# A change to a kernel

A Trainium2 kernel in Tile. Each change is traced through the code before it is run; then its result is given, and at the end why.

## The inputs

From the reference program:

~~~python
D_MODEL = 1024
BATCH = 1
SEQ = 512
DEPTH = 1
ROPE_THETA = 500000.0
POS_OFFSET_MAX = 4096
MLA_HEADS = 8
MLA_NOPE = 64
MLA_ROPE = 32
MLA_V = 64
Q_LORA = 256
KV_LORA = 128
ATTN_QBLOCK = 128
MOBA_HEADS = 8
MOBA_HD = 64
MOBA_ROT = MOBA_HD // 4
MOBA_BLOCK = 256
MOBA_TOPK = 3
MOBA_QCHUNK = 128
MIX_WIDTH = MLA_HEADS * MLA_V + MOBA_HEADS * MOBA_HD
IN_COLS = Q_LORA + KV_LORA + MLA_ROPE + 3 * MOBA_HEADS * MOBA_HD
N_EXPERTS = 32
MOE_TOPK = 4
D_FF = 1024
SWIGLU_LIMIT = 7.0
SWIGLU_ALPHA = 1.702
MOE_BLOCK = 128
DN_ALPHA = (2.0 * DEPTH) ** 0.25
DN_BETA = (8.0 * DEPTH) ** -0.25
kernel_name = 'hymba_mla_moba_gptoss_deepnorm'
~~~

The reference program's inputs, by name, type and shape:

~~~text
x: float32 [1, 512, 1024]
positions: int32 [1, 512]
w_in: float32 [1, 1024, 1952]
q_a_norm: float32 [1, 256]
w_q_b: float32 [1, 256, 768]
kv_a_norm: float32 [1, 128]
w_kv_b: float32 [1, 128, 1024]
w_o: float32 [1, 1024, 1024]
ln1_g: float32 [1, 1024]
ln1_b: float32 [1, 1024]
w_router: float32 [1, 1024, 32]
b_router: float32 [1, 32]
w_gate: float32 [1, 32, 1024, 1024]
b_gate: float32 [1, 32, 1024]
w_up: float32 [1, 32, 1024, 1024]
b_up: float32 [1, 32, 1024]
w_down: float32 [1, 32, 1024, 1024]
b_down: float32 [1, 32, 1024]
ln2_g: float32 [1, 1024]
ln2_b: float32 [1, 1024]
~~~

## The kernel

This version passes the check below. Parts that the changes do not touch are left out, as marked.

~~~python
import math
from contextlib import ExitStack
import numpy as np
import concourse.bass as bass
import concourse.tile as tile
from concourse import mybir
from concourse._compat import with_exitstack
F32 = mybir.dt.float32
F32R = mybir.dt.float32r
BF16 = mybir.dt.bfloat16
I32 = mybir.dt.int32
AF = mybir.ActivationFunctionType
ALU = mybir.AluOpType
AX = mybir.AxisListType
PSUM = bass.MemoryType.PSUM
DRAM = bass.MemoryType.DRAM
P = 128
T = 512
NT = T // P
D = 1024
KD = D // P
E = 32
FF = 1024
DN_ALPHA = 2.0 ** 0.25
NLARGE = 16
NFIX = 2
NEG = -1.0e30
NBMAX = 64
RANK_OF_STEP = [0, 1]
# ... lines 30 to 32 left out
LARGE = [r < NLARGE for r in RANK_OF_STEP]
_C = {}
def _const_array():
    cols = []
    def put(name, a):
        a = np.asarray(a, np.float32)
        off = sum(c.shape[1] for c in cols)
        _C[name] = (off, a.shape[1])
        cols.append(a)
    p = np.arange(P)
    put("ident", np.eye(P))
    put("iota", np.tile(np.arange(T)[None, :], (P, 1)))
    ia = (500000.0 ** (-np.arange(0, 32, 2) / 32.0)).astype(np.float32)
    ib = (500000.0 ** (-np.arange(0, 16, 2) / 16.0)).astype(np.float32)
    put("invrow", np.tile(np.concatenate([ia, ib])[None, :], (P, 1)))
# ... lines 48 to 55 left out
    put("keyrow", np.tile(key[None, :], (P, 1)))
# ... lines 57 to 64 left out
    put("seqrow", np.tile(seq[None, :], (P, 1)))
    put("iodup", np.tile(np.concatenate([np.arange(64)] * 2 + [np.arange(64, 96)] * 4)[None, :], (P, 1)))
    put("j64", np.tile((64.0 * np.arange(8))[None, :], (P, 1)))
    return np.ascontiguousarray(np.concatenate(cols, 1))
CONST = _const_array()
def _const_bf16():
    import ml_dtypes
    p = np.arange(P)
    a = np.concatenate([np.eye(P), np.where(p[None, :] <= p[:, None], 0.0, NEG), p[:, None] < p[None, :],
                        np.ones((P, P))], 1)
    return np.ascontiguousarray(a.astype(ml_dtypes.bfloat16))
CONSTB = _const_bf16()
@with_exitstack
def kernel_body(ctx: ExitStack, tc: tile.TileContext, a: dict, out: bass.AP, dbg=None):
    nc = tc.nc
    dbg = dbg or {}
    V, S, G, PE = nc.vector, nc.scalar, nc.gpsimd, nc.tensor
    cp = ctx.enter_context(tc.tile_pool(name="cp", bufs=1))
    ring = ctx.enter_context(tc.tile_pool(name="ring", bufs=8))
    dr = ctx.enter_context(tc.tile_pool(name="dr", bufs=1, space=DRAM))
    def rtile(name, dt=F32):
        return ring.tile([P, 4096], dt, tag="ring", name=name)
    NW = CONST.shape[1]
    x1d = dr.tile([T, D], F32, name="x1d")
    hxh, hxl = rtile("hxh", F32R), rtile("hxl", F32R)
    hq, hk, hwk, hpt, hwv, hat = (rtile(n) for n in ("hq", "hk", "hwk", "hpt", "hwv", "hat"))
    def k8(ap):
        return ap.rearrange("p (k t) -> p k t", k=KD)
# ... lines 93 to 100 left out
    cst = cp.tile([P, NW], F32, name="cst")
    def C(name):
        o, n = _C[name]
        return cst[:, o:o + n]
    post = cp.tile([P, NT], I32, name="post")
    gT = cp.tile([P, 3], F32, name="gT")
    cstb = cp.tile([P, 4, P], BF16, name="cstb")
    identb, cmaskb, ustrb, onesb = (cstb[:, i, :] for i in range(4))
    epst = cp.tile([P, 3], F32, name="epst")
    dumm = epst[:, 2:3]
    tokc = cp.tile([P, NT - 1, 3], BF16, name="tokc")
# ... lines 112 to 129 left out
    pp = ctx.enter_context(tc.tile_pool(name="pp", bufs=8, space=PSUM))
    def bank(name):
        return pp.tile([P, 512], F32, tag="b", name=name)
    pE = tc.alloc_tile_pool(name="pE", bufs=1, side="right")
    qkT = pE.tile([P, 8, T], F32, name="qkT")
    vmo = pE.tile([P, NT, 512], F32, name="vmo")
    pB = tc.alloc_tile_pool(name="pB", bufs=1)
    def wsplit(src, n, name):
        h = pB.tile([P, 512], F32R, tag="wh", name="h" + name, bufs=3)
        l = pB.tile([P, 512], F32R, tag="wl", name="l" + name, bufs=3)
        S.copy(h[:, 0:n], src)
        V.tensor_tensor(l[:, 0:n], src, h[:, 0:n].bitcast(F32), ALU.subtract)
        return h, l
    def proj_k(ps, k, h, l, n, ts_=range(NT)):
        for t in ts_:
            o = ps[t][:, 0:n]
            tt = slice(t * P, (t + 1) * P)
            PE.matmul(o, xh[:, k, tt], h[:, 0:n], start=(k == 0), stop=False)
            PE.matmul(o, xh[:, k, tt], l[:, 0:n], start=False, stop=False)
            PE.matmul(o, xl[:, k, tt], h[:, 0:n], start=False, stop=(k == KD - 1))
    INV2PI = 1.0 / (2.0 * math.pi)
    MAGIC = 12582912.0
    C1 = 6.28125
    C2 = 2.0 * math.pi - C1
    def sincos(ang, nbuf, sn, cn):
        for dst, sh, off in ((sn, 0.0, 0.0), (cn, 0.25, math.pi / 2)):
            V.tensor_scalar(nbuf, ang, INV2PI, sh, ALU.mult, ALU.add)
            V.tensor_scalar(nbuf, nbuf, MAGIC, None, ALU.add)
            V.tensor_scalar(nbuf, nbuf, MAGIC, None, ALU.subtract)
            yield
            V.scalar_tensor_tensor(dst, nbuf, -C1, ang, ALU.mult, ALU.add)
            V.scalar_tensor_tensor(dst, nbuf, -C2, dst, ALU.mult, ALU.add)
            if off:
                V.tensor_scalar(dst, dst, off, None, ALU.add)
            V.tensor_scalar(dst, dst, 3.1415925, -3.1415925, ALU.min, ALU.max)
            yield
            sins.append(dst)
    cs = pB.tile([P, 2, NT, 24], F32, name="cs")
    posf = pB.tile([P, NT], F32, name="posf")
    ang = pB.tile([P, NT, 24], F32, name="ang")
    nb0 = pB.tile([P, NT, 24], F32, name="nb0")
    sins = []
    def trig():
        V.tensor_copy(posf, post)
        V.tensor_tensor(ang, posf.unsqueeze(2).to_broadcast([P, NT, 24]),
                        C("invrow").unsqueeze(1).to_broadcast([P, NT, 24]), ALU.mult)
        yield from sincos(ang, nb0, cs[:, 1], cs[:, 0])
        V.tensor_scalar(angT, posb_i, C("invT"), None, ALU.mult)
        yield from sincos(angT, nbT, sinT, cosT)
    angT = hk[:, 512:1024]
    nbT = hk[:, 1024:1536]
    sinT = pB.tile([P, T], F32, name="sinT")
    cosT = pB.tile([P, T], F32, name="cosT")
# ... lines 183 to 192 left out
    class Proj:
        def __init__(self):
            self.pend = []
            self.spl = {}
            self.left = 3 * KD * 2
            self.steps = self.gen()
        def adv(self, n=1):
            for _ in range(n):
                next(self.steps, None)
        def split(self, g):
            if g >= 3 * KD or g in self.spl:
                return
            if g == 2 * KD:
                assert prep_done[0]
                nc.sync.dma_start(wV, a["wB"][2])
            w = (wQ, wK, wV)[g // KD]
            self.spl[g] = wsplit(w[:, g % KD, :], 512, f"s{g}")
        def gen(self):
            for ci in range(3):
                ps = [bank(f"pj{ci}{t}") for t in range(NT)]
                for k in range(KD):
# ... lines 214 to 218 left out
                    self.split(g + 1)
                    yield
                    proj_k(ps, k, h, l, 512, (2, 3))
                    self.left -= 1
# ... lines 223 to 225 left out
                    if k < KD - 1:
                        yield
                for t in range(NT):
                    self.evac(ci, t, ps[t])
                if ci:
                    nc.sync.dma_start(wo[ci - 1], a["w_o"][:, 4096 * (ci - 1):4096 * ci])
                yield
        def evac(self, ci, t, ps):
            if ci == 2:
                S.copy(vmo[:, t, :], ps)
                return
            tok = pB.tile([P, 512], F32, tag="tok", name=f"tok{ci}_{t}", bufs=4)
            S.activation(tok, ps, AF.Copy, scale=0.125 if ci == 0 else 1.0)
            tv = tok.rearrange("p (h d) -> p h d", h=8)
            u = pB.tile([P, 8, 2, 8], F32, tag="ropu", name=f"ru{ci}_{t}")
            w_ = pB.tile([P, 8, 2, 8], F32, tag="ropw", name=f"rw{ci}_{t}")
# ... lines 242 to 249 left out
            def tr():
                pt = bank(f"ptok{ci}_{t}")
                for j in range(4):
                    PE.transpose(pt[:, j * P:(j + 1) * P], tok[:, j * P:(j + 1) * P], ident)
                V.tensor_copy(qkT[:, ci * 4:ci * 4 + 4, t * P:(t + 1) * P],
                              pt.rearrange("p (j q) -> p j q", j=4))
            self.pend.append(tr)
    pj = Proj()
    lat = pB.tile([P, NT, 416], F32, name="lat")
    latT = pB.tile([P, 3, T], F32, name="latT")
    junk = pB.tile([P, 256], BF16, name="junk")
    ss = pB.tile([P, 2, NT], F32, name="ss")
    kro = pB.tile([P, NT, 4, 32], F32, name="kro")
    krt = pB.tile([P, 4, NT, 16], F32, name="krt")
    SC_A = 1.0 / math.sqrt(96.0)
    def squares(*ts_):
        for t in ts_:
            S.activation(junk[:, 0:256], pjA[t][:, 0:256], AF.Square, accum_out=ss[:, 0, t:t + 1])
            S.activation(junk[:, 0:128], pjA[t][:, 256:384], AF.Square, accum_out=ss[:, 1, t:t + 1])
# ... lines 269 to 280 left out
    squares(2, 3)
    S.activation(ss[:, 0, :], ss[:, 0, :], AF.Sqrt, scale=1.0 / 256, bias=epst[:, 0:1])
    S.activation(ss[:, 1, :], ss[:, 1, :], AF.Sqrt, scale=1.0 / 128, bias=epst[:, 0:1])
    for t in range(NT):
        S.copy(lat[:, t, 384:416], pjA[t][:, 384:416])
# ... lines 286 to 320 left out
            S.copy(kmT[0:64, h + 1, :], ps[64:128])
        ps = bank(f"pqm{h}")
        for k in range(2):
            PE.matmul(ps, wqv[:, k, h, :], latT[:, k, :], start=(k == 0), stop=(k == 1))
        S.copy(qmT[0:64, h, :], ps[0:64])
        qrt = hpt[:, 512 * (h % 4):512 * (h % 4) + 512]
        V.tensor_tensor(qmT[64:96, h, :], ps[64:96], cosT[64:96], ALU.mult)
        V.tensor_tensor(qrt[64:96], ps[96:128], sinT[96:128], ALU.mult)
        G.tensor_tensor(qmT[64:96, h, :], qmT[64:96, h, :], qrt[64:96], ALU.add)
        pj.adv(1)
    while pj.left > 2 * KD * 2:
        pj.adv(1)
    pj.adv(1)
    for t in range(NT):
        ps = bank(f"pvm{t}")
        PE.matmul(ps, latT[:, 2, t * P:(t + 1) * P], wkvb[:, 512:1024], start=True, stop=True)
        S.copy(vml[:, t, :], ps)
        if t % 2:
            pj.adv(1)
    prep_done[0] = True
    class Unit:
        count = 0
        def __init__(self, pr, i, pool):
            self.pr, self.i, self.pool = pr, i, pool
            self.n = (i + 1) * P
            self.un = Unit.count
            Unit.count += 1
            self.tg = f"{pr}_{i}"
        def scores(self):
            pr, i, n, pool, tg = self.pr, self.i, self.n, self.pool, self.tg
            mla = pr < 4
            qs = slice(i * P, (i + 1) * P)
            self.sc = sc = [bank(f"sc{tg}_{s}") for s in range(2)]
            for s in range(2):
                lo = 64 * s
                if mla:
                    PE.matmul(sc[s][:, :n], qmT[0:96, 2 * pr + s, qs], kmT[0:96, 2 * pr + s, :n],
                              start=True, stop=False)
                else:
                    PE.matmul(sc[s][:, :n], qkT[lo:lo + 64, pr - 4, qs], qkT[lo:lo + 64, pr, :n],
                              start=True, stop=False)
            for s in range(2):
                PE.matmul(sc[s][:, i * P:n], identb, cmaskb, start=False, stop=True)
            nmrs = pool.tile([P, 4], F32, tag="nm", name="nm" + tg, bufs=3)
            self.nm, self.rs = nmrs[:, 0:2], nmrs[:, 2:4]
            self.pb = pb0 if self.un % 2 else pool.tile([P, 2, T], F32, tag="pb", name="pb" + tg)
            for s in range(2):
                V.tensor_reduce(self.nm[:, s:s + 1], sc[s][:, :n], AX.X, ALU.max, negate=True)
            for s in range(2):
                S.activation(self.pb[:, s, :n], sc[s][:, :n], AF.Exp, bias=self.nm[:, s:s + 1], scale=1.0,
                             accum_out=self.rs[:, s:s + 1])
        def norm(self):
            n = self.n
            V.reciprocal(self.rs, self.rs)
            for s in range(2):
                V.tensor_scalar(self.pb[:, s, :n], self.pb[:, s, :n], self.rs[:, s:s + 1], None, ALU.mult)
        def trans(self):
            n, i = self.n, self.i
            self.PT = PTb[self.un % 2]
            for s in range(2):
                pt = bank(f"pt{self.tg}_{s}")
                for j in range(i + 1):
                    PE.transpose(pt[:, j * P:(j + 1) * P], self.pb[:, s, j * P:(j + 1) * P], ident)
                if s == 0:
                    V.tensor_copy(self.PT[:, s, 0:n], pt[:, 0:n])
                else:
                    S.copy(self.PT[:, s, 0:n], pt[:, 0:n])
        def av(self):
            pr, i = self.pr, self.i
            pv = bank("av" + self.tg)
            v, hh = (vml, pr) if pr < 4 else (vmo, pr - 4)
            for j in range(i + 1):
                for s in range(2):
                    c0 = (2 * hh + s) * 64
                    PE.matmul(pv[64 * s:64 * s + 64, 0:P], v[:, j, c0:c0 + 64],
                              self.PT[:, s, j * P:(j + 1) * P], start=(j == 0), stop=(j == i))
            S.copy(attnT[:, pr, i * P:(i + 1) * P], pv[:, 0:P])
    pipe = [None, None]
    def run_units(units, fill):
        for u in units:
            p1, p2_ = pipe
            u.scores()
            if p1 is not None:
                p1.trans()
            fill(u, 0)
            if p2_ is not None:
                p2_.av()
            u.norm()
            fill(u, 1)
            pipe[:] = [u, p1]
    seqB = [(pr, i) for i in range(NT) for pr in range(4)] + [(pr, 0) for pr in range(4, 8)]
    mixps = {}
    def mix(t, k):
        if k == 0:
            mixps[t] = [bank(f"mx{t}{h}") for h in range(2)]
        ps = mixps[t]
        for h in range(2):
            hs = slice(512 * h, 512 * h + 512)
            PE.matmul(ps[h], attnT[:, k, t * P:(t + 1) * P], wo[k // 4][:, k % 4, hs], start=(k == 0),
                      stop=(k == KD - 1))
            if k == KD - 1:
                z = acc[:, t, hs]
                V.scalar_tensor_tensor(z, z, DN_ALPHA, ps[h], ALU.mult, ALU.add)
    def bfill(u, w):
        if u.pr >= 4 or u.i == 3:
            pj.adv(100)
            while pj.pend:
                pj.pend.pop(0)()
            if u.pr >= 4 and w and u.pr < 7:
                mix(0, u.pr - 4)
        else:
            pj.adv(1)
    run_units([Unit(pr, i, pB) for pr, i in seqB], bfill)
    pB.release()
    accp = ctx.enter_context(tc.tile_pool(name="accp", bufs=1))
    acc = accp.tile([P, NT, D], F32, name="acc")
    RT = accp.tile([P, NT, 5, E], BF16, name="RT")
    PG = accp.tile([P, NT, 2 * E], F32, name="PG")
    TTr = accp.tile([P, T], F32R, name="TT")
    TT = TTr.bitcast(F32)
    psel = accp.tile([96, E], BF16, name="psel")
    ordi = accp.tile([1, E], I32, name="ordi")
    nbi = accp.tile([1, 1], I32, name="nbi")
    cnt = accp.tile([P, E + 1], F32, name="cnt")
    rank = accp.tile([P, 1], F32, name="rank")
    capc = accp.tile([P, 1], F32, name="capc")
    nbc = accp.tile([P, 1], F32, name="nbc")
    b3 = accp.tile([96, 2, FF], BF16, name="b3")
    br = accp.tile([P, E], F32, name="br")
    tsn = accp.tile([P, NT, 2], F32, name="tsn")
    xgA = accp.tile([P, KD, 96], F32, name="xgA")
    v0 = accp.tile([P, 6], F32, name="v0")
    sel0 = accp.tile([96, 1], BF16, name="sel0")
    maskd = accp.tile([P, NT, 4, E], BF16, name="maskd")
    pg = accp.tile([P, NT, 4, E], F32, name="pg")
    p2 = tc.alloc_tile_pool(name="p2", bufs=1)
    lng = p2.tile([P, 2, D], F32, name="lng")
    wr = p2.tile([P, KD, E], F32, name="wr")
    bst = [acc[0:96, 2 + i, :] for i in range(2)]
    for i, nm_ in enumerate(("b_gate", "b_up")):
        for r in range(3):
            nc.sync.dma_start(bst[i][32 * r:32 * r + 32, :], a[nm_])
    def ps_gu(name):
        return bank(name)
    def ps_tr(name):
        return bank(name).rearrange("p (a b) -> p a b", a=4)
    def ps_cb(name):
        return [bank(f"{name}c{c}") for c in range(2)]
    def mat64(ps, xt, w, sel, brow, rot=0, ks=range(KD), st=True):
        for k in ks:
            for c in range(2):
                hf = c ^ rot
                PE.matmul(ps[64 * c:64 * c + 64, :], xt[:, k, 0:64], w[k // 4][:, k % 4, hf * 512:(hf + 1) * 512],
                          start=(st and k == 0), stop=(k == KD - 1 and brow is None))
        if brow is not None and ks[-1] == KD - 1:
            for c in range(2):
                PE.matmul(ps[64 * c:64 * c + 64, :], sel.to_broadcast([96, 64]), brow[:, c * 512:(c + 1) * 512],
                          start=False, stop=True)
    def mat32(o, xt, w, sel, brow, ks=range(KD)):
        for k in ks:
            for c in range(4):
                PE.matmul(o[32 * c:32 * c + 32, :], xt[:, k, 64:96], w[k // 4][:, k % 4, c * 256:(c + 1) * 256],
                          start=(k == 0), stop=False)
        if ks[-1] == KD - 1:
            for c in range(4):
                PE.matmul(o[32 * c:32 * c + 32, :], sel.to_broadcast([96, 32]), brow[:, c * 256:(c + 1) * 256],
                          start=False, stop=True)
    def load_acc(t):
        nc.sync.dma_start(acc[:, t, :], a["x"][t * P:(t + 1) * P, :])
    load_acc(0)
    nc.sync.dma_start(lng[:, 0, :], a["ln1_g"].partition_broadcast(P))
    nc.sync.dma_start(lng[:, 1, :], a["ln1_b"].partition_broadcast(P))
    nc.sync.dma_start(wr, a["w_router"])
    nc.sync.dma_start(br, a["b_router"].partition_broadcast(P))
    lnb = p2.tile([P, KD], F32, name="lnb")
    nc.sync.dma_start(lnb, a["ln1_bT"])
    load_acc(1)
    def wload(src, e, name, nchunk=1, halves=(0, 1)):
        sv = src[e].rearrange("o (p k) f -> p (o k f)", p=P)
        ts = []
        for h in halves:
            w = rtile(f"{name}{h}")
            n = 4096 // nchunk
            for c in range(nchunk):
                nc.sync.dma_start(w[:, n * c:n * c + n], sv[:, 4096 * h + n * c:4096 * h + n * c + n])
            ts.append(w.rearrange("p (k f) -> p k f", k=4))
        return ts
    e0 = bass.ds(0, 1)
    early = [wload(a["w_gate"], e0, "wg0"), wload(a["w_up"], e0, "wu0")]
    tk = C("tokid")
    G.tensor_copy(tokc[:, :, 0], tk[:, 0:NT - 1])
    G.tensor_copy(tokc[:, :, 1], tk[:, NT:2 * NT - 1])
    G.memset(tokc[:, :, 2], 1.0)
    def bias_prep(i):
        bs = bst[i]
        S.copy(b3[:, i], bs)
        G.tensor_tensor(bs[32:64], bs[32:64], b3[32:64, i], ALU.subtract)
        G.tensor_tensor(bs[64:96], bs[64:96], b3[64:96, i], ALU.subtract)
        yield
        S.copy(b3[32:64, i], bs[32:64])
        S.copy(b3[64:96, i], bs[64:96])
        G.tensor_tensor(bs[64:96], bs[64:96], b3[64:96, i], ALU.subtract)
        yield
        S.copy(b3[64:96, i], bs[64:96])
        yield
    iota = C("iota")
    oh0 = p2.tile([P, NT - 1, 64], BF16, name="oh0")
    ohx = p2.tile([P, 32], F32, name="ohx")
    sel32 = p2.tile([P, E], F32, name="sel32")
    m0 = p2.tile([P, 1], BF16, name="m0")
    p0 = v0[:, 5:6]
    x1T = qkT[:, 0:4, 0:2 * P]
    x1s, shb = {}, {}
    def router_const():
        pb_ = bank("prc")
        for k in range(KD):
            PE.matmul(pb_[:, 0:E], lnb[:, k:k + 1].to_broadcast([P, P]), wr[:, k, :], start=(k == 0),
                      stop=(k == KD - 1))
        V.tensor_tensor(br, br, pb_[:, 0:E], ALU.add)
        V.tensor_scalar(sel32, iota[:, 0:E], C("eid"), None, ALU.is_equal)
    def gen_ln(t):
        z = acc[:, t, :]
        st = p2.tile([P, 2, 6], F32, tag="lnst", name=f"lnst{t}", bufs=2)
        mv = p2.tile([P, 2], F32, tag="lnmv", name=f"lnmv{t}", bufs=2)
        nb = p2.tile([P, 1], F32, tag="lnnb", name=f"lnnb{t}", bufs=2)
        for h in range(2):
            V.bn_stats(st[:, h, :], z[:, h * 512:(h + 1) * 512])
            if t == NT - 1:
                yield
        V.bn_aggr(mv, st)
        S.activation(nb, mv[:, 1:2], AF.Sqrt, scale=1.0, bias=epst[:, 1:2])
        yield
        for h in range(2):
            hs = slice(512 * h, 512 * h + 512)
            V.scalar_tensor_tensor(z[:, hs], z[:, hs], mv[:, 0:1], lng[:, 0, hs], ALU.subtract, ALU.mult)
        V.reciprocal(nb, nb)
        yield
        for h in range(2):
            pt = bank(f"x1p{t}{h}").rearrange("p (j q) -> p j q", j=4)
            for j in range(4):
                PE.transpose(pt[:, j, :], z[:, (4 * h + j) * P:(4 * h + j + 1) * P], ident)
            S.copy(x1T[:, 2 * h:2 * h + 2, :], pt.rearrange("p (r j) q -> p r (j q)", r=2))
        x1 = x1s[t] = p2.tile([P, D], F32, tag="x1", name=f"x1_{t}")
        for h in range(2):
            hs = slice(512 * h, 512 * h + 512)
            V.scalar_tensor_tensor(x1[:, hs], z[:, hs], nb, lng[:, 1, hs], ALU.mult, ALU.add)
        nc.sync.dma_start(x1d[t * P:(t + 1) * P, :], x1)
        if "x1" in dbg:
            nc.sync.dma_start(dbg["x1"][t * P:(t + 1) * P, :], x1)
        yield
        pl = bank(f"pl{t}")
        for k in range(KD):
            c = k % 4
            PE.matmul(pl[32 * c:32 * c + 32, 0:P], wr[:, k, :], x1T[:, k // 2, k % 2 * P:k % 2 * P + P], start=(k < 4), stop=(k >= 4))
        ls = x1T[:, 0, 0:P]
        V.tensor_copy(ls, pl[:, 0:P])
        S.activation(z, x1, AF.Copy, scale=DN_ALPHA)
        yield
        sh = shb[t] = bank(f"pl2{t}")
        pl2 = sh[:, 256:256 + E]
        PE.matmul(pl2, ls, sel32, start=True, stop=True)
        lg = p2.tile([P, E], F32, tag="lg", name=f"lg{t}")
        V.scalar_tensor_tensor(lg, pl2, nb, br, ALU.mult, ALU.add)
        if "lg" in dbg:
            nc.sync.dma_start(dbg["lg"][:, t, :], lg)
        mx = p2.tile([P, 8], F32, tag="mx8", name=f"mx8{t}")
        mi = p2.tile([P, 8], mybir.dt.uint32, tag="mi8", name=f"mi8{t}")
        tv = p2.tile([P, 4], F32, tag="tv", name=f"tv{t}")
        ts, nv0 = tsn[:, t, 0:1], tsn[:, t, 1:2]
        mif = p2.tile([P, 4], F32, tag="mif", name=f"mif{t}")
        eq = p2.tile([P, 4, E], F32, tag="eq", name=f"eq{t}")
        V.max(mx, lg)
        if t == NT - 1:
            V.tensor_tensor(m0, lg[:, 0:1], mx[:, 3:4], ALU.is_ge)
            yield
            ppx0 = sh[:, 300:301]
            PE.matmul(ppx0, ustrb, m0, start=True, stop=True)
            V.scalar_tensor_tensor(p0, ppx0, 1.0, m0, ALU.add, ALU.mult)
            V.tensor_scalar(ohx, iota[:, 1:33], p0, None, ALU.is_equal)
            yield
        V.max_index(mi, mx, lg)
        V.tensor_copy(mif, mi[:, 0:4])
        V.tensor_tensor(eq, iota[:, 0:E].unsqueeze(1).to_broadcast([P, 4, E]),
                        mif.unsqueeze(2).to_broadcast([P, 4, E]), ALU.is_equal)
        V.tensor_reduce(maskd[:, t, 0, :], eq.rearrange("p k e -> p e k"), AX.X, ALU.max)
        V.tensor_scalar(nv0, mx[:, 0:1], -1.0, None, ALU.mult)
        S.activation(tv, mx[:, 0:4], AF.Exp, bias=nv0, scale=1.0, accum_out=ts)
        S.activation(pg[:, t, 1, :], lg, AF.Exp, bias=nv0, scale=1.0)
        yield
        ppx = sh[:, 320:320 + E]
        PE.matmul(ppx, ustrb, maskd[:, t, 0, :], start=True, stop=(t == 0))
        for t2 in range(t):
            PE.matmul(ppx, onesb, maskd[:, t2, 0, :], start=False, stop=(t2 == t - 1))
        V.scalar_tensor_tensor(pg[:, t, 3, :], ppx, 1.0, maskd[:, t, 0, :], ALU.add, ALU.mult)
        if t < NT - 1:
            V.tensor_scalar(oh0[:, t, :], iota[:, 1:65], pg[:, t, 3, 0:1], None, ALU.is_equal)
        if t == NT - 2:
            yield
        V.tensor_scalar(pg[:, t, 3, :], pg[:, t, 3, :], -1.0, None, ALU.add)
        pos0, va, vb = pg[:, t, 3, 0:1], v0[:, 2:3], v0[:, 3:4]
        if t < NT - 1:
            V.tensor_scalar(va, pos0, 64.0, 32.0, ALU.is_ge, ALU.mult)
            V.tensor_tensor(pos0, pos0, va, ALU.add)
        else:
            V.tensor_scalar(va, p0, 33.0, v0[:, 1:2], ALU.is_ge, ALU.mult)
            V.tensor_scalar(vb, p0, 0.5, 64.0, ALU.is_ge, ALU.mult)
            V.scalar_tensor_tensor(va, va, p0, vb, ALU.add, ALU.add)
            V.tensor_scalar(pos0, va, -1.0, None, ALU.add)
        V.tensor_copy(maskd[:, t, 1:4, :], maskd[:, t, 0:1, :].to_broadcast([P, 3, E]))
        V.reciprocal(ts, ts)
        V.scalar_tensor_tensor(pg[:, t, 0, :], pg[:, t, 1, :], ts, maskd[:, t, 0, :], ALU.mult, ALU.mult)
        V.tensor_copy(pg[:, t, 1:3, :], pg[:, t, 0:1, :].to_broadcast([P, 2, E]))
        yield
    lns = [gen_ln(t) for t in range(NT)]
    bq = (x_ for i in range(2) for x_ in bias_prep(i))
    wd0 = []
    wdv = a["w_down"][e0].rearrange("o (p k) f -> p (o k f)", p=P)
    e1 = bass.ds(1, 1)
    w64 = bank
    def load_d0(h):
        wd0.append(rtile(f"wd0{h}"))
        nc.sync.dma_start(wd0[h], wdv[:, 4096 * h:4096 * h + 4096])
    def ln(t, n=1):
        for _ in range(n):
            next(lns[t])
    def bias():
        next(bq, None)
    def load_acc23():
        load_acc(2)
        load_acc(3)
    FILL = {
        (1, 0): [(mix, 0, 3)], (1, 1): [(mix, 0, 4), (bias,)], (1, 2): [(mix, 0, 5)],
        (1, 3): [(mix, 0, 6), (mix, 0, 7), (ln, 0), (bias,)], (1, 4): [(mix, 1, 0)],
        (1, 5): [(mix, 1, 1), (ln, 0), (bias,)],
        (1, 6): [(router_const,), (mix, 1, 2)], (1, 7): [(mix, 1, 3), (ln, 0), (bias,)],
        (2, 0): [(mix, 1, 4), (ln, 0)], (2, 1): [(mix, 1, 5), (ln, 0), (bias,)], (2, 2): [(mix, 1, 6)],
        (2, 3): [(mix, 1, 7), (ln, 1), (ln, 0), (bias,), (load_acc23,)], (2, 4): [(mix, 2, 0)],
        (2, 5): [(mix, 2, 1), (ln, 1)],
        (2, 6): [(mix, 2, 2)], (2, 7): [(mix, 2, 3), (ln, 1)],
        (3, 0): [(mix, 2, 4), (ln, 1)], (3, 1): [(mix, 2, 5), (ln, 1)], (3, 2): [(mix, 2, 6)],
        (3, 3): [(mix, 2, 7), (ln, 2), (ln, 1)], (3, 4): [(mix, 3, 0), (ln, 2)], (3, 5): [(mix, 3, 1), (ln, 2)],
        (3, 6): [(mix, 3, 2), (ln, 2)], (3, 7): [(mix, 3, 3), (ln, 2)],
    }
    def run_fill(fs):
        for f, *args_ in fs:
            f(*args_)
    def cfill(u, w):
        q = 2 * (u.pr - 4) + w
        run_fill(FILL[u.i, q])
    run_units([Unit(pr, i, p2) for i in range(1, NT) for pr in range(4, 8)], cfill)
    def gather_early():
        px0 = bank("px0")
        for t in range(NT - 1):
            PE.matmul(px0[0:64, 0:2], oh0[:, t, :], tokc[:, t, 0:2], start=(t == 0), stop=(t == NT - 2))
        for t in range(NT - 1):
            PE.matmul(px0[:, 8:9], onesb, maskd[:, t, 0, 0:1], start=(t == 0), stop=(t == NT - 2))
        i0 = p2.tile([64, 1], F32, name="i0")
        ii0 = p2.tile([64, 1], I32, name="ii0")
        V.tensor_reduce(i0, px0[0:64, 0:2], AX.X, ALU.add)
        V.tensor_copy(ii0, i0)
        xg = p2.tile([P, 2, T], F32, tag="pb", name="xg0").rearrange("p a b -> p (a b)")
        G.indirect_dma_start(out=xg[0:64], out_offset=None, in_=x1d[0:(NT - 1) * P, :],
                             in_offset=bass.IndirectOffsetOnAxis(ap=ii0, axis=0))
        V.tensor_copy(v0[:, 0:1], px0[:, 8:9])
        V.tensor_scalar(v0[:, 1:2], v0[:, 0:1], -64.0, 0.0, ALU.add, ALU.max)
        return xg
    def rows64(xg):
        xv = xg.rearrange("n (p k) -> n k p", k=KD)
        for h in range(2):
            pt = ps_tr(f"pxg0{h}")
            for j in range(4):
                PE.transpose(pt[:, j, 0:64], xv[0:64, 4 * h + j, :], ident[0:64, 0:64])
            if h == 0:
                S.copy(xgA[:, 0:4, 0:64], pt[:, :, 0:64])
            else:
                V.tensor_copy(xgA[:, 4:8, 0:64], pt[:, :, 0:64])
    u7, u6 = pipe
    load_d0(0)
    mix(3, 4)
    u7.trans()
    ln(2)
    xg0 = gather_early()
    u6.av()
    mix(3, 5)
    for _ in lns[2]:
        pass
    u7.av()
    load_d0(1)
    early.append([t_.rearrange("p (k f) -> p k f", k=4) for t_ in wd0])
    S.activation(dumm, epst[:, 0:1], AF.Sqrt)
    if "attnT" in dbg:
        nc.sync.dma_start(dbg["attnT"], attnT)
    mix(3, 6)
    rows64(xg0)
    for h in range(2):
        hs = slice(512 * h, 512 * h + 512)
        ps = mixps[3][h]
        PE.matmul(ps, attnT[:, 7, 3 * P:4 * P], wo[1][:, 3, hs], start=False, stop=True)
        z = acc[:, 3, hs]
        V.scalar_tensor_tensor(z, z, DN_ALPHA, ps, ALU.mult, ALU.add)
        ln(3)
    next1 = [wload(a["w_gate"], e1, "wg1", halves=(0,))]
    V.tensor_scalar(sel0, C("eid")[0:96], 0.0, None, ALU.is_equal)
    pg0 = bank("pg0")
    def g64(*ks):
        mat64(pg0, xgA, early[0], sel0, b3[:, 0, :], ks=ks)
    ln(3, 2)
    S.activation(dumm, epst[:, 0:1], AF.Exp)
    G.tensor_copy(RT[:, :, 0, :], tk[:, 0:NT].unsqueeze(2).to_broadcast([P, NT, E]))
    G.tensor_copy(RT[:, :, 1, :], tk[:, NT:].unsqueeze(2).to_broadcast([P, NT, E]))
    g64(0, 1, 2)
    ln(3)
    next1[0] += wload(a["w_gate"], e1, "wg1", halves=(1,))
    g64(3)
    ln(3)
    g64(4)
    ln(3)
    g64(5)
    ln(3)
    g64(6)
    x3v = x1s[NT - 1].rearrange("n (p k) -> n k p", k=KD)
    px3 = shb[NT - 1]
    for k in range(KD):
        PE.matmul(px3[:, 32 * k:32 * k + 32], x3v[:, k, :], ohx, start=(k == 0), stop=(k == KD - 1))
    S.copy(xgA[:, :, 64:96], px3[:, 0:256].rearrange("p (k n) -> p k n", k=KD))
    g64(7)
    for _ in lns[3]:
        pass
    p2.release()
    pE.release()
    p3 = ctx.enter_context(tc.tile_pool(name="p3", bufs=1))
    xgB = p3.tile([P, KD, 96], F32, name="xgB")
    bd3 = p3.tile([96, D], F32R, name="bd3")
    Y = [p3.tile([P, 2, 512], F32R, name=f"Y{i}") for i in range(2)]
    Z = [p3.tile([P, 4, 256], F32R, name=f"Z{i}") for i in range(2)]
    ip = p3.tile([P, 2], F32, name="ip")
    iz = p3.tile([P, 4], F32, name="iz")
    Yo = [z_.rearrange("p a b -> p (a b)").rearrange("p (a b) -> p a b", a=2) for z_ in Z]
    ipo = iz[:, 0:2]
    def bdown_load():
        b = p3.tile([P, D], F32, tag="xg", name="bds")[0:96]
        for r in range(3):
            nc.sync.dma_start(b[32 * r:32 * r + 32], a["b_down"])
        return b
    def bdown_prep(b):
        S.copy(bd3, b)
        V.tensor_tensor(bd3[32:64], b[32:64], bd3[32:64].bitcast(F32), ALU.subtract)
    def route_oh(n, posc, large):
        No = 256 if large else 128
        oh = p3.tile([P, NT, 256], BF16, tag="oh", name=f"oh{n}")
        V.tensor_tensor(oh[:, :, 0:No], C("iodup")[:, 0:No].unsqueeze(1).to_broadcast([P, NT, No]),
                        posc.to_broadcast([P, NT, No]), ALU.is_equal)
        return oh
    def route_tiles(n):
        xs = p3.tile([P, 2, 8], F32, tag="xs", name=f"xs{n}", bufs=3)
        ix = p3.tile([P, 2], F32, tag="ix", name=f"ix{n}", bufs=4)
        gt = p3.tile([P, 2], F32, tag="gt", name=f"gt{n}", bufs=4)
        ii = p3.tile([96, 1], I32, tag="ii", name=f"ii{n}", bufs=3)
        return xs, ix, gt, ii
    def route_mm(px, oh, rhs_t, large, n):
        for c in range(2 if large else 1):
            for t in range(NT):
                PE.matmul(px[:, 8 * c:8 * c + n], oh[:, t, 128 * c:128 * c + 128], rhs_t(t),
                          start=(t == 0), stop=(t == NT - 1))
    def gather(n, ii, ix, large):
        Cn = 96 if large else 64
        V.tensor_copy(ii[0:64], ix[0:64, 0:1])
        if large:
            V.tensor_copy(ii[64:96], ix[64:96, 1:2])
        xg = p3.tile([P, D], F32, tag="xg", name=f"xg{n}")
        G.indirect_dma_start(out=xg[0:Cn], out_offset=None, in_=x1d,
                             in_offset=bass.IndirectOffsetOnAxis(ap=ii[0:Cn], axis=0))
        return xg
    def route_info(n, oh, rhs_t, large):
        px = ps_tr(f"px{n}").rearrange("p a b -> p (a b)")
        route_mm(px, oh, rhs_t, large, 5)
        nx = 2 if large else 1
        xs, ix, gt, ii = route_tiles(n)
        V.tensor_copy(xs[:, 0:nx, 0:5], px[:, 0:16].rearrange("p (a b) -> p a b", a=2)[:, 0:nx, 0:5])
        V.tensor_tensor(ix[:, 0:nx], xs[:, 0:nx, 0], xs[:, 0:nx, 1], ALU.add)
        V.tensor_reduce(gt[:, 0:nx], xs[:, 0:nx, 2:5], AX.X, ALU.add)
        return ii, ix, gt
    def route(n, oh, rhs_t, large):
        ii, ix, gt = route_info(n, oh, rhs_t, large)
        return gather(n, ii, ix, large), ix, gt
    def load_x(n, xg, large):
        Cn = 96 if large else 64
        xgT = (xgA, xgB)[n % 2]
        xv = xg.rearrange("n (p k) -> n k p", k=KD)
        for h in range(2):
            pt = ps_tr(f"pxg{n}{h}")
            for j in range(4):
                PE.transpose(pt[:, j, 0:Cn], xv[0:Cn, 4 * h + j, :], ident[0:Cn, 0:Cn])
            S.copy(xgT[:, 4 * h:4 * h + 4, 0:Cn], pt[:, :, 0:Cn])
        return xgT
    def matd32(ps, ht, wd, lam, ks):
        for k in ks:
            for c in range(4):
                q = (c - lam) % 4
                PE.matmul(ps[32 * c:32 * c + 32, 0:256], ht[:, k, :], wd[k // 4][:, k % 4, q * 256:(q + 1) * 256],
                          start=(k == 0), stop=(k == KD - 1))
    def swi_g1(n, pgt, N):
        g = p3.tile([P, N], F32, tag=f"g{N}", name=f"g{n}")
        sg = p3.tile([P, 512], F32, tag="sg", name=f"sg{n}")[:, 0:N]
        V.tensor_scalar(g, pgt, 7.0, None, ALU.min)
        S.activation(sg, g, AF.Sigmoid, scale=1.702)
        return g, sg
    def swi_g2(g, sg):
        V.tensor_tensor(g, g, sg, ALU.mult)
    def swi_u(n, g, pup, N):
        u = p3.tile([P, 512], F32, tag="sg", name=f"u{n}") if N == 512 else \
            p3.tile([P, N], F32, tag=f"u{N}", name=f"u{n}")
        V.tensor_scalar(u, pup, 7.0, -7.0, ALU.min, ALU.max)
        V.scalar_tensor_tensor(u, u, 1.0, g, ALU.add, ALU.mult)
        return u
    class Combine:
        def __init__(self, pair, grp, t, first):
            self.pair, self.grp, self.t, self.first = pair, grp, t, first
        def prep(self):
            ts_ = slice(self.t * P, (self.t + 1) * P)
            self.ohp = p3.tile([P, 2, P], F32R, tag="ohp", name=f"ohp{self.pair}_{self.t}")
            for c in range(2):
                V.tensor_scalar(self.ohp[:, c, :], iota[:, ts_], ip[:, c:c + 1], None, ALU.is_equal)
            if self.grp is not None:
                self.ohz = p3.tile([P, 4, P], F32R, tag="ohz", name=f"ohz{self.pair}_{self.t}")
                for q in range(4):
                    V.tensor_scalar(self.ohz[:, q, :], iota[:, ts_], iz[:, q:q + 1], None, ALU.is_equal)
        def mm(self):
            ts_ = slice(self.t * P, (self.t + 1) * P)
            self.cb = cb = ps_cb(f"cb{self.pair}_{self.t}")
            if self.first:
                for c in range(2):
                    PE.matmul(cb[c], TTr[0:96, ts_], bd3[:, c * 512:(c + 1) * 512], start=True, stop=False)
            for c in range(2):
                for pi in range(2):
                    PE.matmul(cb[c], self.ohp[:, c, :], Y[pi][:, c, :],
                              start=(not self.first and pi == 0), stop=(self.grp is None and pi == 1))
            if self.grp is not None:
                for q in range(4):
                    for pi in range(2):
                        PE.matmul(cb[q // 2][:, (q % 2) * 256:(q % 2 + 1) * 256], self.ohz[:, q, :],
                                  Z[pi][:, q, :], start=False, stop=(pi == 1 and q % 2 == 1))
        def add(self):
            for c in range(2):
                av = acc[:, self.t, c * 512:(c + 1) * 512]
                V.tensor_tensor(av, av, self.cb[c], ALU.add)
    def combine_single(n, t):
        cb = ps_cb(f"cs{n}_{t}")
        ts_ = slice(t * P, (t + 1) * P)
        ohp = p3.tile([P, 2, P], F32R, tag="ohp", name=f"ohs{n}_{t}", bufs=1)
        for c in range(2):
            V.tensor_scalar(ohp[:, c, :], iota[:, ts_], ipo[:, c:c + 1], None, ALU.is_equal)
        for c in range(2):
            r = slice(64 * c, 64 * c + 64)
            for pi in range(2):
                PE.matmul(cb[c], ohp[r, c, :], Yo[pi][r, c, :], start=(pi == 0), stop=(pi == 1))
        for c in range(2):
            av = acc[:, t, c * 512:(c + 1) * 512]
            V.tensor_tensor(av, av, cb[c], ALU.add)
    def emit_y(pd, ix, gt, par, Yt, ipt):
        for c in range(2):
            r = slice(64 * c, 64 * c + 64)
            hf = c ^ par
            S.activation(Yt[0][r, hf, :], pd[r], AF.Copy, scale=gt[r, 0:1])
            V.scalar_tensor_tensor(Yt[1][r, hf, :], pd[r], gt[r, 0:1], Yt[0][r, hf, :].bitcast(F32),
                                   ALU.mult, ALU.subtract)
            V.tensor_copy(ipt[r, hf:hf + 1], ix[r, 0:1])
    def transpose_h(n, h):
        hT = p3.tile([P, KD, 64], F32, tag="hT", name=f"hT{n}")
        pt = ps_tr(f"pht{n}")
        for j in range(4):
            PE.transpose(pt[:, j, :], h[:, j * P:(j + 1) * P], ident)
        S.copy(hT.rearrange("p (c j) n -> p c j n", c=2), pt.rearrange("p j (c n) -> p c j n", c=2))
        return hT
    nop2 = lambda: None
    def step_small(n, par, xt, sel, wg, wu, wd, ix, gt, cbs, pre=nop2, mid=nop2):
        if cbs:
            cbs[0].prep()
        pre()
        pg_ = ps_gu(f"pg{n}")
        mat64(pg_, xt, wg, sel, b3[:, 0, :])
        g, sg = swi_g1(n, pg_, 512)
        if cbs:
            cbs[0].mm()
# ... lines 905 to 944 left out
    def large_tail(n, par, lam, xt, sel, g, gz, sgz, pu_, puz, wu, wd, ig, mid2, mid3, mid4, end):
# ... lines 946 to 954 left out
        hT3 = p3.tile([P, KD, 32], F32, tag="hT3", name=f"hT3{n}")
# ... lines 956 to 977 left out
    def ov_mat(ps, xt, src, es, sel, brow):
        sv = src[es].rearrange("o (p k) f -> p (o k f)", p=P)
        w = [outb.rearrange("p (k f) -> p k f", k=4)] * 2
        for h in range(2):
            nc.sync.dma_start(outb, sv[:, 4096 * h:4096 * h + 4096])
            mat64(ps, xt, w, sel, brow, ks=range(4 * h, 4 * h + 4))
    def overflow(nv):
        tbd = dr.tile([NBMAX, P, 10], F32, name="tbd")
# ... lines 986 to 1029 left out
        with tc.For_i(0, nv, 1) as i:
            row = p3.tile([P, 10], F32, name="ovrow")
            nc.sync.dma_start(row, tbd[bass.ds(i, 1)].rearrange("o p f -> p (o f)"))
            ei = p3.tile([1, 1], I32, name="ovei")
# ... lines 1034 to 1036 left out
            sel = p3.tile([96, 1], BF16, name="ovsel")
            V.tensor_copy(sel, row[0:96, 8:9])
            rt = p3.tile([P, NT, 5], BF16, name="ovrt")
            gr_ = p3.tile([P, NT], F32, name="ovgr")
# ... lines 1041 to 1079 left out
    def lstep(s):
        e = nc.sync.value_load(ordi[0:1, s:s + 1], min_val=0, max_val=E - 1)
        es = bass.ds(e, 1)
        return (wload(a["w_gate"], es, f"wg{s}"), wload(a["w_up"], es, f"wu{s}"),
                wload(a["w_down"], es, f"wd{s}"))
    def roh(s):
        return route_oh(s, PG[:, :, s:s + 1], LARGE[s])
    def rstep(s, oh):
        return route(s, oh, lambda t: RT[:, t, :, s], LARGE[s])
# ... lines 1089 to 1096 left out
    def sct(n, rows=P):
        o = scr_off[0]
        scr_off[0] += n
        return scr[0:rows, o:o + n]
# ... lines 1101 to 1141 left out
    lp = p3.tile([P, 20], F32, name="lp")
# ... lines 1143 to 1184 left out
    def ln2_stats(t):
        st = p3.tile([P, 2, 6], F32, tag="lnst", name=f"lnst2{t}", bufs=2)
        mv = p3.tile([P, 2], F32, tag="lnmv", name=f"lnmv2{t}", bufs=4)
        nb = p3.tile([P, 2], F32, tag="lnnb", name=f"lnnb2{t}", bufs=4)
        for h in range(2):
            V.bn_stats(st[:, h, :], acc[:, t, h * 512:(h + 1) * 512])
        V.bn_aggr(mv, st)
        S.activation(nb[:, 0:1], mv[:, 1:2], AF.Sqrt, scale=1.0, bias=epst[:, 1:2])
        lnv[t] = mv, nb
    def ln2_apply(t, mode, later=None):
# ... lines 1195 to 1198 left out
        for h in range(2):
# ... lines 1200 to 1203 left out
            if mode[h] == "A":
# ... lines 1205 to 1207 left out
                continue
            S.activation(o, z, AF.Identity, scale=nb[:, 0:1], bias=nb[:, 1:2])
            G.tensor_tensor(o, o, gg, ALU.mult)
            if mode[h] == "C":
# ... lines 1212 to 1214 left out
            def add(o=o, bb=bb, ov=ov):
                V.tensor_tensor(o, o, bb, ALU.add)
                nc.sync.dma_start(ov, o)
            later.append(add)
    def step_last(xt, sel, wg, wu, wd, ix, gt):
        n = E - 1
        sm = p3.tile([P, 256], F32, tag="u256", name="lsm")
        pavg, hfc, pm, mvl, mus, dl, sd, idf = (sm[:, o:o + w] for o, w in (
            (0, P), (128, 1), (129, 1), (130, 2), (132, 2), (134, 1), (135, 1), (136, 1)))
        idx = p3.tile([P, 1], I32, name="idx")
        stl = p3.tile([P, 6], F32, name="stl")
        ohl = p3.tile([P, NT, P], F32R, tag="ohz", name="ohl")
# ... lines 1227 to 1240 left out
        def comb(t):
            cb = ps_cb(f"cl{t}")
            for c in range(2):
                r = slice(64 * c, 64 * c + 64)
                for pi in range(2):
                    PE.matmul(cb[c], ohl[r, t, :], Y[pi][r, c, :], start=(pi == 0), stop=(pi == 1))
            for c in range(2):
                av = acc[:, t, c * 512:(c + 1) * 512]
                V.tensor_tensor(av, av, cb[c], ALU.add)
        def rows(ts):
            for t in ts:
                for c in range(2):
                    PE.matmul(pd[64 * c:64 * c + 64, :], ohf[:, t, :], acc[:, t, c * 512:(c + 1) * 512],
                              start=(t == 0), stop=False)
# ... lines 1255 to 1286 left out
        V.scalar_tensor_tensor(dl, dl, dl, mus[:, 1:2], ALU.mult, ALU.add)
        S.activation(sd, dl, AF.Sqrt, scale=1.0, bias=epst[:, 1:2])
        res = p3.tile([P, 512], F32, tag="g512", name="res")
        V.scalar_tensor_tensor(res, pd, mus[:, 0:1], gl[:, 0, :], ALU.subtract, ALU.mult)
# ... lines 1291 to 1296 left out
    def redo(nv):
# ... lines 1298 to 1301 left out
        for t in range(NT):
# ... lines 1303 to 1306 left out
            for c in range(2):
                av = acc[:, t, c * 512:(c + 1) * 512]
                V.scalar_tensor_tensor(av, av, oh[:, T + t:T + t + 1], cb[c], ALU.mult, ALU.add)
        overflow(nv)
        S.activation(dumm, epst[:, 0:1], AF.Sqrt)
# ... lines 1312 to 1314 left out
    ohf = p3.tile([P, NT, 64], F32, name="ohf")
# ... lines 1316 to 1332 left out
        def ld(s=s):
            if s + 1 < E:
                xts[s + 1] = load_x(s + 1, routed[s + 1][0], LARGE[s + 1])
            if s + 2 < E:
                routed[s + 2] = rstep(s + 2, ohs.pop(s + 2))
        def oh_(s=s):
            if s + 2 < E:
                ohs[s + 2] = roh(s + 2)
                if s + 2 == E - 1:
                    G.tensor_copy(ohf, ohs[s + 2][:, :, 0:64])
# ... lines 1343 to 1345 left out
            def mid0():
                routed[1] = rstep(1, roh(1))
                ohs[0] = roh(0)
            def mid30():
                bdown_prep(bds)
                ig0.extend(route_info(0, ohs.pop(0), lambda t: RT[:, t, :, 0], True))
                late_prep()
                oh_()
# ... lines 1354 to 1420 left out
def kernel(**inputs):
# ... lines 1422 to 1426 left out
    aps = {k: nc.dram_tensor(k, v.shape, mybir.dt.from_np(v.dtype), kind="ExternalInput").ap()
           for k, v in arrs.items()}
    o = nc.dram_tensor("out_0_dram", (T, D), F32, kind="ExternalOutput").ap()
# ... lines 1430 to 1434 left out
~~~

## The check

Each version is built for the chip and then run in the instruction-level simulator with its race detector on. The run must end, and the outputs must be finite and agree with the reference within bounds. A version can fail by a data race, a semaphore race, a deadlock, NaN or inf, wrong values, a read of memory that it has not written, or a refusal by the build. The simulator fills memory that was never written with NaN and refuses most reads of bytes that still belong to an earlier tile. Tile gives a tile its slot at its first write; tiles of one tag take their slots in the order in which the code first writes them, while other ready work may be reordered; a deadlock over slots is found when the kernel is built.

## Change 1, to the kernel above

~~~diff
--- before.py
+++ after.py
@@ -518,6 +518,7 @@
         G.tensor_tensor(bs[64:96], bs[64:96], b3[64:96, i], ALU.subtract)
         yield
         S.copy(b3[32:64, i], bs[32:64])
+        yield
         S.copy(b3[64:96, i], bs[64:96])
         G.tensor_tensor(bs[64:96], bs[64:96], b3[64:96, i], ALU.subtract)
         yield
@@ -654,11 +655,10 @@
         (1, 5): [(mix, 1, 1), (ln, 0), (bias,)],
         (1, 6): [(router_const,), (mix, 1, 2)], (1, 7): [(mix, 1, 3), (ln, 0), (bias,)],
         (2, 0): [(mix, 1, 4), (ln, 0)], (2, 1): [(mix, 1, 5), (ln, 0), (bias,)], (2, 2): [(mix, 1, 6)],
-        (2, 3): [(mix, 1, 7), (ln, 1), (ln, 0), (bias,), (load_acc23,)], (2, 4): [(mix, 2, 0)],
-        (2, 5): [(mix, 2, 1), (ln, 1)],
-        (2, 6): [(mix, 2, 2)], (2, 7): [(mix, 2, 3), (ln, 1)],
-        (3, 0): [(mix, 2, 4), (ln, 1)], (3, 1): [(mix, 2, 5), (ln, 1)], (3, 2): [(mix, 2, 6)],
-        (3, 3): [(mix, 2, 7), (ln, 2), (ln, 1)], (3, 4): [(mix, 3, 0), (ln, 2)], (3, 5): [(mix, 3, 1), (ln, 2)],
+        (2, 3): [(ln, 0), (bias,)], (2, 4): [(mix, 1, 7), (ln, 1)],
+        (2, 5): [(mix, 2, 0), (bias,)], (2, 6): [(mix, 2, 1), (ln, 1)], (2, 7): [(mix, 2, 2), (bias,), (load_acc23,)],
+        (3, 0): [(mix, 2, 3), (ln, 1)], (3, 1): [(mix, 2, 4), (mix, 2, 5), (ln, 1)], (3, 2): [(mix, 2, 6), (ln, 1)],
+        (3, 3): [(ln, 1)], (3, 4): [(mix, 2, 7), (ln, 2)], (3, 5): [(mix, 3, 0), (mix, 3, 1), (ln, 2)],
         (3, 6): [(mix, 3, 2), (ln, 2)], (3, 7): [(mix, 3, 3), (ln, 2)],
     }
     def run_fill(fs):
@@ -699,8 +699,8 @@
     mix(3, 4)
     u7.trans()
     ln(2)
+    u6.av()
     xg0 = gather_early()
-    u6.av()
     mix(3, 5)
     for _ in lns[2]:
         pass
~~~

### Trace

1. Hunks, in order.
- `bias_prep`: one more `yield`, between `S.copy(b3[32:64, i], bs[32:64])` and `S.copy(b3[64:96, i], bs[64:96])`. Touches `b3` and `bst` (which is `acc[0:96, 2+i]`).
- `FILL`: rows (2,3) to (3,5) rearranged. Touches the trace order of `mix`, `ln`, `bias`, `load_acc23`, hence `acc`, `mixps` banks, `x1T`, `x1` and `oh0`.
- Tail: `u6.av()` moves ahead of `xg0 = gather_early()`. Touches one "av" bank, `PTb` and `attnT[:, 6, ...]`.

2. Is `bias_prep` finished before `load_acc23` overwrites its source? Each call now has 4 segments, so 8 `next` calls are needed. `(bias,)` stands at (1,1), (1,3), (1,5), (1,7), (2,1), (2,3), (2,5), (2,7): 8. In (2,7) the eighth comes before `(load_acc23,)` in the same list. The split parts touch rows 32:64 and 64:96 in their former order. `load_acc(2)` is also traced before `mix(2, 7)`, which reads `acc[:, 2]`, at (3,4). This one closes.

3. Do the mixes keep k order and find `attnT` written? Row 1: k=6 at (2,2), k=7 at (2,4). Row 2: k=0,1,2 at (2,5),(2,6),(2,7); k=3 at (3,0); k=4,5 at (3,1); k=6 at (3,2); k=7 at (3,4). Row 3: k=0,1 at (3,5), k=2 at (3,6), k=3 at (3,7), then 4 to 7 in the tail. In `run_units`, `p2_.av()` runs between fill 0 and fill 1. Unit (6,2) gets its `av` under u=(4,3), between (3,0) and (3,1); unit (7,2) under u=(5,3), between (3,2) and (3,3). So `mix(2, 6)` at (3,2) and `mix(2, 7)` at (3,4) both come after their writer. `mix(1, 7)` at (2,4) follows the `av` of (7,1), which lies between (2,2) and (2,3). All are ordered by writer first.

4. Bank pressure: does any rearranged holder starve the 8 slots of tag "b"? Row 1's pair closes at (2,4), and row 2's opens at (2,5); row 2's closes at (3,4), and row 3's opens at (3,5). Only one pair is open at a time. The long-lived `shb[1]` spans (3,2) to (3,3). With 2 mix banks, 1 `shb` and 2 score banks, 5 are held, leaving 3 for transients whose readers do not depend on later PE work. No cycle shows.

5. `ln(0)`: segments end at the Sqrt yield, the reciprocal, x1, the `z` scaling, the Exp, and the last yield, which is 6. Calls: (1,3), (1,5), (1,7), (2,0), (2,1), (2,3) = 6. `ln(1)`: (2,4), (2,6), (3,0), (3,1), (3,2), (3,3) = 6, the first right after `mix(1, 7)` in the same list. `x1T` and tag "x1" are reused at (3,0), after `ln(0)` used them last at (2,0)/(2,1). Both generators run to their end.

6. `ln(2)`: t=2 equals `NT - 2`, so it has 7 segments. Segment 1 stats, 2 first normalise, 3 transposes and the `x1d` store, 4 `pl`, 5 logits, `maskd[:, 2, 0, :]` and Exp, 6 `ppx` and
`V.tensor_scalar(oh0[:, t, :], iota[:, 1:65], pg[:, t, 3, 0:1], None, ALU.is_equal)`
up to `if t == NT - 2: yield`, 7 the rest. The old table called it at (3,3), (3,4), (3,5), (3,6), (3,7), 5 calls, and the tail's `ln(2)` made 6. The new table has it at (3,4), (3,5), (3,6), (3,7), 4 calls; (3,3) now holds only `(ln, 1)`. The tail's `ln(2)` is then the fifth and stops at the yield after Exp.

7. Who writes `oh0[:, 2, :]` before `gather_early()` reads it? Its loop `for t in range(NT - 1)` issues `PE.matmul(px0[0:64, 0:2], oh0[:, t, :], tokc[:, t, 0:2], ...)` for t = 0, 1, 2. `oh0[:, 0]` comes from (2,3) and `oh0[:, 1]` from (3,3). `oh0[:, 2]` is written only in segment 6, which now first runs in `for _ in lns[2]: pass`, after `gather_early()` and `mix(3, 5)`. No other printed line writes `oh0`. Dependencies follow trace order, so the later write is held behind the read and cannot rescue it. `oh0` is a `p2` tile, opened after `pB.release()`: 64 BF16 columns per partition of that third are unwritten, either fresh or left from an earlier tile.

8. The other operands of `gather_early`: `maskd[:, 2, 0, :]` is in segment 5, which has run; `x1d` rows 256 to 383 are stored in segment 3, which has run. Only `oh0[:, 2, :]` is missing.

9. The moved `u6.av()`: its `PT` was filled by unit 6's `trans`, run in the last `run_units` trip, and `u7.trans()` uses the other `PTb` entry. Its `attnT` write precedes `mix(3, 6)`. Closed by that order.

10. Weighing: bias, mixes, banks and the moved `av` hold. The lost `ln(2)` call leaves the matmul at t=2 reading `oh0` bytes that nobody wrote, on every schedule, before any value could reach an output. The forecast is a refused or uninitialised read there, ahead of any NaN downstream.

Verdict before the run: it reads memory that it has not written, or goes out of bounds (chance of passing: 3 in 100).

### Result

The version read memory that it had not written, or went out of bounds.

~~~text
RuntimeError: Attempt to read data for sbuf tensor oh0_1611 (id: 178) accessed memory that's potentially conflicting with
  - tok1_1_878 (line 237, id: 107)
~~~

## Trying a fix

Steps 6 and 7 found it: tensor `oh0_1611` (id 178) is the `oh0` read for t = 2, and `tok1_1_878` (id 107, line 237) is the earlier `pB` tile still owning those bytes. The repair must supply `ln(2)`'s sixth segment before `gather_early()`; (3,3) precedes `mix(2, 7)`, so the tail suits.

~~~diff
--- before.py
+++ after.py
@@ -699,5 +699,5 @@
     mix(3, 4)
     u7.trans()
-    ln(2)
+    ln(2, 2)
     u6.av()
     xg0 = gather_early()
~~~

Four `FILL` calls and two in the tail bring `ln(2)` through segment 6, so `oh0[:, 2, :]` is written before the matmul reads it; the loop over `lns[2]` still runs segment 7. Segments 5 and 6 now stand together, sharing bank `shb[2]`, which is finished with before `av` and `px0` take theirs. The remaining risk is a bank cycle or another fault among the rearranged fills that the first stop hid; the counts make that unlikely. Chance of passing: 88 in 100.

The patched version passed the check.

The pass confirms the cause: with the tail's `ln(2, 2)`, six segments precede `gather_early()`. The patch cures the fault and keeps the whole change, the moved `u6.av()` included; segments 5 and 6 of `ln(2)` are then traced with nothing between them. By the count, a second `(ln, 2)` in the (3,7) entry, after `mix(3, 3)`, would also bring segment 6 ahead of the gather; that was not run. The patched version was not run on a chip, and no hunk was tested alone.

## Why change 1 failed

The rule comes from the stated check and the message: most reads of bytes that still belong to an earlier tile are refused, so a tile's writer has to be traced before its reader. Before the change, the table had one more `(ln, 2)` entry, at (3,3), five in all, so the tail's `ln(2)` was the sixth call.

By the code a chip would be harmed too (not run): leftover bits would enter the sums in `px0`, which become the row indices `ii0` of the indirect DMA.

The trace in hindsight. The forecast was right. Steps 6 and 7 decided it and hold. Recounting gives eight `bias` calls and six each of `ln(0)` and `ln(1)`, as steps 2 and 5 say. The result settles step 7's "either fresh or left from an earlier tile": at least part of the read lies on an earlier tile. The refusal came in the simulator, after a build that would have reported a deadlock over slots, which agrees with step 4. The failing run stopped there, so it did not test the values behind the moved `av` of step 9. The patched version keeps the new table and `u6.av()` ahead of the gather, and its pass covers those values.

To carry over. When a fill table that advances generators is rearranged, recount each generator's calls up to every outside reader of its results, including extra yields taken only for one index such as `if t == NT - 2`. A later loop that drains the generator does not help a read traced before it.
